# A change to a kernel

A Trainium2 kernel in Tile. Each change is traced through the code before it is run; then its result is given, and at the end why.

## The inputs

From the reference program:

~~~python
D_MODEL = 2048
BATCH = 1
SEQ = 256
DEPTH = 1
NSA_HEADS = 8
NSA_GROUPS = 2
NSA_HPG = NSA_HEADS // NSA_GROUPS
NSA_HD = 128
CMP_LEN = 32
CMP_STRIDE = 16
CMP_HID = 256
SLC_LEN = 64
SLC_TOPK = 16
WINDOW = 512
Q_BLOCK = 128
ML_HEADS = 4
ML_DQK = 128
ML_DV = 256
ML_CHUNK = 64
ML_CONV = 4
D_FF = 5632
FFN_CONV = 3
ALPHA = (2 * DEPTH) ** 0.25
BETA = (8 * DEPTH) ** -0.25
LN_EPS = 1e-5
NEG_INF = -1e30
IN_SIZES = (NSA_HEADS * NSA_HD, 3 * 2 * NSA_GROUPS * NSA_HD, 3 * NSA_HEADS,
            2 * ML_HEADS * ML_DQK, ML_HEADS * ML_DV, 2 * ML_HEADS, ML_HEADS * ML_DV, 2 * D_MODEL)
IN_COLS = (NSA_HEADS * NSA_HD + 3 * 2 * NSA_GROUPS * NSA_HD + 3 * NSA_HEADS
           + 2 * ML_HEADS * ML_DQK + ML_HEADS * ML_DV + 2 * ML_HEADS + ML_HEADS * ML_DV + 2 * D_MODEL)
kernel_name = "nsa_mlstm_convffn_hybrid"
_drawn_inputs = setup_inputs
def setup_inputs(seed: int = 0) -> dict:
    key = jax.random.key(seed)
    ks = jax.random.split(key, 24)
    def nrm(k, shape, scale):
        return jax.random.normal(k, shape, jnp.float32) * scale
    d = D_MODEL
    ml_qk_w = 2 * ML_HEADS * ML_DQK
    f_bias = jnp.linspace(3.0, 6.0, ML_HEADS)[None, :] + nrm(ks[9], (DEPTH, ML_HEADS), 0.1)
    i_bias = nrm(ks[10], (DEPTH, ML_HEADS), 0.1)
    return {
        "x": nrm(ks[0], (BATCH, SEQ, d), 1.0),
        "c": nrm(ks[1], (BATCH, d), 1.0),
        "w_ada": nrm(ks[2], (DEPTH, d, 6 * d), d ** -0.5),
        "b_ada": nrm(ks[3], (DEPTH, 6 * d), 0.01),
        "w_in": nrm(ks[4], (DEPTH, d, IN_COLS), d ** -0.5),
        "cmp_pe": nrm(ks[5], (DEPTH, 2, CMP_LEN, NSA_HD), 0.02),
        "cmp_w1": nrm(ks[6], (DEPTH, 2, CMP_LEN * NSA_HD, CMP_HID), (CMP_LEN * NSA_HD) ** -0.5),
        "cmp_w2": nrm(ks[7], (DEPTH, 2, CMP_HID, NSA_HD), CMP_HID ** -0.5),
        "ml_conv_w": nrm(ks[8], (DEPTH, ML_CONV, ml_qk_w), ML_CONV ** -0.5),
        "ml_conv_b": nrm(ks[11], (DEPTH, ml_qk_w), 0.01),
        "ml_gate_b": jnp.concatenate([i_bias, f_bias], axis=-1),
        "ml_norm_g": 1.0 + nrm(ks[12], (DEPTH, ML_HEADS * ML_DV), 0.02),
        "w_br_nsa": nrm(ks[13], (DEPTH, NSA_HEADS * NSA_HD, d), (NSA_HEADS * NSA_HD) ** -0.5),
        "w_br_ml": nrm(ks[14], (DEPTH, ML_HEADS * ML_DV, d), (ML_HEADS * ML_DV) ** -0.5),
        "w_o": nrm(ks[15], (DEPTH, d, d), BETA * d ** -0.5),
        "w_up": nrm(ks[16], (DEPTH, d, 2 * D_FF), d ** -0.5),
        "ffn_conv_w": nrm(ks[17], (DEPTH, FFN_CONV, D_FF), FFN_CONV ** -0.5),
        "ffn_conv_b": nrm(ks[18], (DEPTH, D_FF), 0.01),
        "w_down": nrm(ks[19], (DEPTH, D_FF, d), BETA * D_FF ** -0.5),
        "ln_g": 1.0 + nrm(ks[20], (DEPTH, 2, d), 0.02),
        "ln_b": nrm(ks[21], (DEPTH, 2, d), 0.01),
    }
def setup_inputs(seed=0):
    import zlib
    import numpy as np
    out = dict(_drawn_inputs(seed))
    spreads = {}
    factors = {'b_ada': 6.782,
     'cmp_pe': 198.59,
     'ml_conv_b': 23.334,
     'ml_norm_g': 92.963,
     'ffn_conv_b': 22.893,
     'ln_b': 3.865}
    for name, (base, spread) in spreads.items():
        noise = np.random.default_rng([zlib.crc32(name.encode()), seed]).standard_normal(out[name].shape)
        drawn = base * np.exp(spread * noise) if base else spread * noise
        out[name] = __import__('jax').numpy.asarray(drawn.astype(out[name].dtype))
    for name, factor in factors.items():
        out[name] = (out[name] * factor).astype(out[name].dtype)
    return out
~~~

## The kernel

This version passes the check below. Parts that the changes do not touch are left out, as marked.

~~~python
from contextlib import ExitStack
import concourse.bass as bass
import concourse.tile as tile
from concourse import mybir
from concourse._compat import with_exitstack
F32 = mybir.dt.float32
F32R = mybir.dt.float32r
AF = mybir.ActivationFunctionType
ALU = mybir.AluOpType
AX = mybir.AxisListType
PSUM = bass.MemoryType.PSUM
P = 128
S = 256
D = 2048
KD = D // P
H, G, HPG, HD = 8, 2, 4, 128
NCMP = 15
CMP_LEN, CMP_STRIDE = 32, 16
MH, MDV = 4, 256
DFF = 5632
KF = DFF // P
ALPHA = 2 ** 0.25
EPS = 1e-5
NEG = -1e30
SCALE = HD ** -0.5
# ... lines 26 to 40 stand in the diff
PTV = 2
YA = 2
ACOLS = 2596
AW = 392
A_MO, A_G, A_IF, A_V, A_MV = 0, 1024, 1048, 1056, 1568
C_ID, C_U, C_CADD, C_C01, C_SEL, C_ONE, C_N = 0, 128, 256, 288, 320, 352, 360
(R_C, R_BADA, R_CW, R_CB, R_PE, R_NG, R_N) = (0, 16, 112, 144, 152, 216, 224)
R_FB, R_FN = 3 * KF, 4 * KF
@with_exitstack
def build(ctx: ExitStack, tc: tile.TileContext, d, out, dbg=None):
# ... lines 51 to 55 left out
    p0 = ctx.enter_context(tc.tile_pool(name="p0", bufs=1))
    wp = ctx.enter_context(tc.tile_pool(name="wp", bufs=1))
    psm = ctx.enter_context(tc.tile_pool(name="psm", bufs=4, space=PSUM))
    psa = ctx.enter_context(tc.tile_pool(name="psa", bufs=4, space=PSUM))
# ... lines 60 to 65 left out
    st0 = p0.tile([P, 4, 6], F32, name="st_0", tag="st", bufs=2)
    msk = p0.tile([P, P], F32, name="msk", tag="t2", bufs=NT2)
    xt = p0.tile([P, 2, D], F32, name="xt", tag="t16")
    ident = cst[:, C_ID:C_ID + P]
    upper = cst[:, C_U:C_U + P]
    ones = cst[:, C_ONE:C_ONE + 1].to_broadcast([P, P])
    sel4 = cst[:, C_SEL:C_SEL + 32]
# ... lines 73 to 78 stand in the diff
        return pool.tile([P, 512], dt, name=name, tag="b")
    def load(src):
        n = src.shape[-1]
        t = wp.tile([P, 1024], F32, name="w", tag="w", bufs=WB[0])
        nc.sync.dma_start(t[:, :n], src)
        return t
    lows = []
    def behind(ins, other):
        tc.add_manual_dep(ins.ins, other.ins.name, mybir.DependencyInfo(
            mybir.DependencyClass.NoSync, mybir.DependencyReason.DATA), reason="order")
    def halves(off=0, offl=None):
        wh = wp.tile([P, 1024 + OFFN], F32R, name="wh", tag="wh", bufs=WB[1])[:, off:off + 1024]
        wl = wp.tile([P, 1024 + OFFN], F32R, name="wl", tag="wl", bufs=WB[2])
        offl = off if offl is None else offl
        return wh, wl[:, offl:offl + 1024]
    def load_split(src, off=0, offl=None):
        n = src.shape[-1]
        t = load(src)
        wh, wl = halves(off, offl)
        nc.scalar.copy(wh[:, :n], t[:, :n])
        lows.append(nc.vector.tensor_sub(wl[:, :n], t[:, :n], wh[:, :n]))
        return wh, wl
    def split_into(t, hi, lo):
        nc.scalar.copy(hi, t)
        nc.vector.tensor_sub(lo, t, hi)
    def mm_b(ps, wh, wl, i, xt, k, start, stop):
        a, b = wh[:, i * P:(i + 1) * P], wl[:, i * P:(i + 1) * P]
        mm(ps, a, xt[:, k, 0, :], start, False)
        mm(ps, a, xt[:, k, 1, :], False, False)
        mm(ps, b, xt[:, k, 0, :], False, stop)
    def mm_a(ps, xt, k, t, wh, wl, start, stop):
# ... lines 110 to 116 stand in the diff
        nc.scalar.activation(s, var, AF.Sqrt, bias=epsc)
        nc.vector.tensor_scalar(v, var, EPS, -0.5, op0=ALU.add, op1=ALU.mult)
        yield
        nc.vector.reciprocal(s, s)
        yield
        if n == 1:
            nc.vector.scalar_tensor_tensor(q, s, v, s, op0=ALU.mult, op1=ALU.mult)
# ... lines 124 to 126 left out
        yield
        nc.vector.scalar_tensor_tensor(out_ap, q, 1.5, s, op0=ALU.add, op1=ALU.mult)
        yield
    def rstd(var, out_ap, n, nm):
        for _ in rstd_steps(var, out_ap, n, nm):
            pass
    cs = t2([P, KD], "cs")
# ... lines 134 to 136 left out
    def load_x(t, c):
        nc.sync.dma_start(xt[:, t, c:c + 1024], d["x"][t * P:(t + 1) * P, c:c + 1024])
    def condition():
# ... lines 140 to 142 left out
        for i in range(4):
            ps = bank(psm, "ps_c")
            for j in range(4):
                nc.tensor.transpose(ps[:, j * P:(j + 1) * P],
                                    cs[:, 4 * i + j:4 * i + j + 1].to_broadcast([P, P]), ident)
            nc.scalar.copy(crow[:, i * 512:(i + 1) * 512], ps)
    def row_sum(t, m, k, i):
        return nc.vector.scalar_tensor_tensor(
            t, t, 1.0, crow[:, i * 1024:(i + 1) * 1024], op0=ALU.mult, op1=ALU.mult,
            accum_out=parts[:, row(m), k, i:i + 1])
    def summed(m, n, k0, k1):
        o, v = modc[:, m:m + n, k0:k1], parts[:, row(m):row(m) + n, k0:k1, :]
        nc.vector.tensor_add(o, v[:, :, :, 0], v[:, :, :, 1])
        nc.vector.tensor_add(o, o, bada[:, m:m + n, k0:k1])
    def ada_chunk(m, k):
        for i in range(2):
            t = load(d["w_ada"][(m * KD + k) * 2 + i])
            def products(t=t, i=i):
                ins = row_sum(t, m, k, i)
                if lows:
                    behind(ins, lows[-1])
            yield products
    def ada_cols(m, n, k0, k1, then=None):
        for k in range(k0, k1):
            for i in range(n):
                for j, products in enumerate(ada_chunk(m + i, k)):
                    if (k, i, j) != (k1 - 1, n - 1, 1):
                        yield products
        def last():
            products()
            summed(m, n, k0, k1)
            if then:
                then()
        yield last
    def ada_rows(m, dst, c):
        yield from ada_cols(m, 1, 8 * c, 8 * c + 8)
        for _ in range(YA):
            yield
        for i in range(2):
            k = 8 * c + 4 * i
            ps = bank(psa, "ps_adar")
            for j in range(4):
                nc.tensor.transpose(ps[:, j * P:(j + 1) * P],
                                    modc[:, m, k + j:k + j + 1].to_broadcast([P, P]), ident)
# ... lines 187 to 192 left out
    class Ticker:
# ... lines 194 to 201 left out
        def tick(self, n):
            self.flush()
            self.credit = self.credit + n if self.q else 0.0
            while self.credit >= 1 and self.q:
                self.credit -= 1
                try:
                    f = next(self.q[0])
                    if f:
                        self.late.append(f)
                except StopIteration:
                    self.q.pop(0)
                    self.credit += 1
        def until(self, ready):
            self.flush()
            while not ready():
                f = next(self.q[0])
                if f:
                    f()
        def drain(self):
            self.flush()
            while self.q:
                run_all(self.q.pop(0))
# ... lines 224 to 226 left out
    pg = gst.enter_context(tc.tile_pool(name="pg", bufs=1))
    def big(name, offset=0):
        t = p0.tile([P, 2 * KD * S + OFFN], F32R, name=name, tag="hT")[:, offset:offset + 2 * KD * S]
        return t.rearrange("p (k a b) -> p k a b", k=KD, a=2)
    hT = big("hT")
    nT = pg.tile([P, KD, S], F32, name="nT", tag="u16")
# ... lines 233 to 237 left out
    def nmr(mv):
        nc.vector.tensor_scalar(mv[:, 1:2], mv[:, 0:1], mv[:, 2:3], -1.0, op0=ALU.mult, op1=ALU.mult)
    def ln_start(st, nm):
        mv = p0.tile([P, 3], F32, name="mv_" + nm, tag="mv", bufs=4)
        nc.vector.bn_aggr(mv[:, 0:2], st)
        steps = rstd_steps(mv[:, 1:2], mv[:, 2:3], 1, nm)
        next(steps)
        return mv, steps
    def ln_aggr(st, nm):
        mv, steps = ln_start(st, nm)
        for _ in steps:
# ... lines 249 to 251 left out
    def normalise(c):
        for t in range(2):
            v = xt[:, t, c * 512:(c + 1) * 512]
            nc.scalar.activation(v, v, AF.Identity, bias=mvx[t][:, 1:2], scale=mvx[t][:, 2:3])
    def turn(p):
        ps = bank(psa, "ps_nT")
        for i in range(2):
            for t in range(2):
                k = 2 * p + i
                nc.tensor.transpose(ps[:, (2 * i + t) * P:(2 * i + t + 1) * P],
                                    xt[:, t, k * P:(k + 1) * P], ident)
        nc.scalar.copy(nT[:, 2 * p:2 * p + 2, :], ps.rearrange("p (a b) -> p a b", a=2))
    def warm(n):
        ps = bank(psa, "ps_warm")
        for _ in range(n):
            nc.tensor.matmul(ps.rearrange("p (a b) -> p a b", a=4), identr,
                             identr[:, None, :].to_broadcast([P, 4, P]), start=True, stop=True)
    moded = [0]
    def modulated(k0, k1):
        tmp = t2([P, 2, S], "hm")[:, :k1 - k0, :]
        for k in range(k0, k1):
            nc.scalar.activation(tmp[:, k - k0, :], nT[:, k, :], AF.Identity,
                                 bias=modc[:, 0, k:k + 1], scale=modc[:, 1, k:k + 1])
        nc.scalar.copy(hT[:, k0:k1, 0, :], tmp)
        return lambda: nc.vector.tensor_sub(hT[:, k0:k1, 1, :], tmp, hT[:, k0:k1, 0, :])
    def modulate_in(k0, k1):
        modulated(k0, k1)()
        moded[0] = k1
    def ada_mod(k0, k1):
        while k0 < k1:
            k = k0 + 1 if k1 - k0 < 3 else k0 + 2
            yield from ada_cols(0, 2, k0, k, lambda k0=k0, k=k: modulate_in(k0, k))
            k0 = k
    gates0 = pg.tile([P, OFFN + 2 * NU0 * 512], F32, name="gates0", tag="gates0")[:, OFFN:]
    gates0 = gates0.rearrange("p (u t n) -> p u t n", u=NU0, t=2)
    ast = ExitStack()
    pa = ast.enter_context(tc.tile_pool(name="pa", bufs=1))
    identr = pa.tile([P, P], F32R, name="identr")
    maskr = pa.tile([P, P], F32R, name="maskr")
    accC = pa.tile([P, 4, S], F32, name="accC", tag="c4")
    KT = pa.tile([P, G, 2, 2, P], F32, name="KT")
    accQ = pa.tile([P, H, S], F32, name="accQ")
    MV1 = MDV + 1
    accM = pa.tile([P, 8, S], F32, name="accM", tag="m8")
# ... lines 296 to 298 left out
    def conv():
        for b in range(8):
            cw = lambda j: prm[:, R_CW + 4 * b + j:R_CW + 4 * b + j + 1]
            y = t2([P, S], "cvt")
            nc.scalar.activation(y, accM[:, b, :], AF.Identity, bias=prm[:, R_CB + b:R_CB + b + 1],
                                 scale=cw(3))
            for j in (2, 1, 0):
                sh = 3 - j
                nc.vector.scalar_tensor_tensor(y[:, sh:], accM[:, b, :S - sh], cw(j), y[:, sh:],
                                               op0=ALU.mult, op1=ALU.add)
            nc.scalar.activation(accM[:, b, :], y, AF.Silu)
    kcT = pa.tile([P, 2, 16], F32, name="kcT")
    vcm = pa.tile([16, 2, P], F32, name="vcm")
    def compress():
        gTs = []
        w2t = t2([P, 2, 2, P], "w2t")
        nc.sync.dma_start(w2t, d["cmp_w2"].rearrange("p (a b c) -> p a b c", a=2, b=2))
        for kv in range(2):
# ... lines 317 to 325 left out
            ps = bank(psa, "ps_hid")
            for i in range(8):
                t = load(d["cmp_w1"][kv * 8 + i])
                for l in range(4):
                    mm(ps[32 * l:32 * l + 32, :256],
                       xe[:, 4 * i + l, :, :].rearrange("p g n -> p (g n)"),
                       t[:, l * 256:(l + 1) * 256], i == 0, i == 7)
                yield
            hp = t2([P, 256], "hp")
            nc.vector.tensor_copy(hp, ps[:, :256])
            ps = bank(psa, "ps_hs")
            for ho in range(2):
                mm(ps[:, ho * 32:(ho + 1) * 32], hp[:, ho * P:(ho + 1) * P], sel4, True, True)
            gt = pa.tile([P, 2, 32], F32, name="gT%d" % kv)
            nc.scalar.activation(gt, ps[:, :64].rearrange("p (a b) -> p a b", a=2), AF.Gelu_apprx_tanh)
            gTs.append(gt)
        ps = bank(psa, "ps_kc")
        for ho in range(2):
            mm(ps[:, :32], w2t[:, 0, ho, :], gTs[0][:, ho, :], ho == 0, ho == 1)
        nc.vector.tensor_copy(kcT, ps[:, :32].rearrange("p (a b) -> p a b", a=2))
        ps = bank(psa, "ps_vc")
        for g in range(2):
            for ho in range(2):
                mm(ps[:16, g * P:(g + 1) * P], gTs[1][:, ho, g * 16:(g + 1) * 16], w2t[:, 1, ho, :],
                   ho == 0, ho == 1)
        nc.vector.tensor_copy(vcm, ps[:16, :2 * P].rearrange("p (a b) -> p a b", a=2))
    def dest_b(i):
# ... lines 353 to 356 left out
        if i < 8:
            return accQ[:, 2 * i - 8:2 * i - 6, :], None
        return accM[:, 2 * i - 16:2 * i - 14, :], None
    def keep_a(gi, c, pss):
        aw = AW if c < 4 else 512
        for t in range(2):
            dst, src = projA[:, t, c * AW:(c + 1) * AW], pss[t][:, :aw]
            if c >= 4:
                dst = mv1[:, t, 2 * c - 8:2 * c - 6, :MDV]
                src = src.rearrange("p (h v) -> p h v", v=MDV)
            if gi == 0:
                nc.scalar.copy(dst, src)
            else:
                nc.vector.tensor_add(dst, src, dst)
    def begin():
        kn = GROUPS[0]
        items = [it for k in range(kn) for it in [(k, m, i) for m in range(2) for i in range(2)] + [(k,)]]
        tiles = []
        def fetch(n):
            for _ in range(n):
                if len(tiles) < len(items):
                    it = items[len(tiles)]
                    tiles.append(load(d["w_in_v"][it[0]] if len(it) == 1 else
                                      d["w_ada"][(it[1] * KD + it[0]) * 2 + it[2]]))
        used = [0]
        def use():
            it, t = items[used[0]], tiles[used[0]]
            used[0] += 1
            if len(it) == 3:
                row_sum(t, it[1], it[0], it[2])
                fetch(1)
                return None
            wh, wl = halves()
            nc.scalar.copy(wh, t)
            def low():
                nc.vector.tensor_sub(wl, t, wh)
                fetch(1)
            return wh, wl, low
        def stats(t, c):
# ... lines 396 to 414 stand in the diff
        stats(1, 1)
        for _ in steps:
            pass
        nmr(mv)
        stats(1, 2)
        stats(1, 3)
        mv, steps = ln_start(st[1], "x1")
        mvx.append(mv)
        use()
# ... lines 424 to 472 stand in the diff
    gb = pa.tile([P, 8], F32, name="gb")
    nc.sync.dma_start(gb, d["ml_gate_b"][0:1, :].to_broadcast([P, 8]))
    gif = pa.tile([P, 2, 8], F32, name="gif")
    sm = pa.tile([P, 8, 2, 4], F32, name="sm")
    lf, mn, fc, uc, mc, em, den, rr = [sm[:, i] for i in range(8)]
    sc8 = pa.tile([P, 3, 16], F32, name="sc8")
    cadd = cst[:, C_CADD:C_CADD + 32].rearrange("p (t n) -> p t n", t=2)
    c01 = cst[:, C_C01:C_C01 + 32].rearrange("p (t n) -> p t n", t=2)
    def gate_steps(misc):
        mT, nT4 = misc[0:4, 0, :], misc[0:4, 2:4, :].rearrange("p a b -> p (a b)")
        Pc = misc[:, 1, :].rearrange("p (t h n) -> p t h n", t=2, h=H)
        Pf = Pc.rearrange("p t h n -> p (t h) n")
# ... lines 485 to 487 left out
        nc.vector.scalar_tensor_tensor(lf, gif[:, :, 4:8], -1.0, gif[:, :, 4:8], op0=ALU.mult, op1=ALU.min)
        nc.scalar.activation(lf, lf, AF.Exp)
        nc.scalar.activation(lf, lf, AF.Ln, bias=1.0)
        nc.vector.tensor_sub(lf, mn, lf)
        nc.scalar.activation(gsig, projA[:, :, A_G:A_G + 24], AF.Sigmoid)
        nc.scalar.activation(so, so, AF.Sigmoid)
        yield
        ps = bank(psa, "ps_F")
        mm(ps[:, 0:4], upper, lf[:, 0, :], True, True)
        mm(ps[:, 4:8], ones, lf[:, 0, :], True, False)
        mm(ps[:, 4:8], upper, lf[:, 1, :], False, True)
# ... lines 499 to 510 stand in the diff
        nc.scalar.activation(Pf, Pf, AF.Exp, scale=SCALE)
        nc.vector.tensor_reduce(sc8[:, 1, :], Pf, axis=AX.X, op=ALU.add)
        nc.vector.reciprocal(sc8[:, 1, :], sc8[:, 1, :])
        nc.vector.tensor_mul(sc8[:, 2, :].rearrange("p (t h) -> p t h", t=2),
# ... lines 515 to 535 stand in the diff
        while True:
            wh, wl = load_split(src[next(tiles)][:, :width * per], off)
            work()
            for i in range(per):
                yield wh[:, i * width:(i + 1) * width], wl[:, i * width:(i + 1) * width]
    wb, wa, wv = (stream(d[n], w, p, o, f) for n, w, p, o, f in (
        ("w_in_b", P, 8, OFFB, 0), ("w_in_a", AW, 2, 0, 0), ("w_in_v", 512, 2, 0, GROUPS[0])))
# ... lines 543 to 549 stand in the diff
                return
            comp.clear()
            tk.tick(rate[0])
        if nxt:
            if gi:
                v = [bank(psm, "ps_a%d" % i) for i in range(4)]
                for k in range(k0, k0 + kn):
                    tk.until(lambda: moded[0] > k)
                    for c in range(2):
                        wh, wl = next(wv)
                        for t in range(2):
                            mm_a(v[2 * c + t], hT, k, t, wh, wl, k == k0, k == k0 + kn - 1)
                for c in range(2):
                    keep_a(gi, 4 + c, v[2 * c:2 * c + 2])
            tk.add(ada_mod(k0 + kn, k0 + kn + GROUPS[gi + 1]))
            rate[0] = SUMS[gi][0]
        for b in range(NBLK):
            if b % 2 == 0:
                ps = bank(psa if nxt and b % 4 == 0 else psm, "ps_b")
            for k in range(k0, k0 + kn):
                wh, wl = next(wb)
                mm_b(ps[:, (b % 2) * S:(b % 2 + 1) * S], wh, wl, 0, hT, k, k == k0, k == k0 + kn - 1)
            if b % 2 == 1:
                dst, kind = dest_b(b // 2)
                src = (ps.rearrange("p (w t k) -> p w t k", w=2, t=2) if kind
                       else ps.rearrange("p (a b) -> p a b", a=2))
                if gi == 0:
                    nc.scalar.copy(dst, src)
                else:
                    nc.vector.tensor_add(dst, src, dst)
                if not nxt and b == 3:
                    comp.append(compress())
                    tk.add(ada_cols(3, 2, 0, KD))
                if not nxt and b == NBLK - 1:
                    conv()
        if nxt:
            rate[0] = SUMS[gi][1]
        for c in range(4 if nxt else 6):
            pss = [bank(psm, "ps_a%d" % t) for t in range(2)]
            aw = AW if c < 4 else 512
            for k in range(k0, k0 + kn):
# ... lines 591 to 597 stand in the diff
                if c == 2:
                    while comp:
                        work()
                    misc = pa.tile([P, 4, S], F32, name="misc", tag="c4")
                    steps = gate_steps(misc)
                    next(steps)
        k0 += kn
        if gi == len(GROUPS) - 2:
            tk.drain()
    dump("hT", hT.bitcast(F32))
    dump("accC", accC)
    dump("accQ", accQ)
    dump("projA", projA)
    def rows_gen(w, i0, tiles, xT, nm):
        pss = [bank(psm, "ps_%s%d" % (nm, t)) for t in range(2)]
        for i in range(tiles):
            wh, wl = load_split(w[i0 + i])
            for j in range(2):
                k = 2 * i + j
                for t in range(2):
                    mm_a(pss[t], xT, k, t, wh[:, j * 512:(j + 1) * 512], wl[:, j * 512:(j + 1) * 512],
                         k == 0, k == 2 * tiles - 1)
            yield
        yield pss
    def rows(w, i0, tiles, xT, rate, nm):
        for pss in rows_gen(w, i0, tiles, xT, nm):
            if pss is None:
                tk.tick(rate)
        return pss
    held = {}
    def fill_gen():
        for u in range(NU0 + NU1):
            for pss in rows_gen(d["w_mg"], u * 8, 8, hT, "mg"):
                if pss is None:
                    yield
            if u < NU0:
                for t in range(2):
                    nc.scalar.copy(gates0[:, u, t, :], pss[t])
            else:
                held[u] = pss
    filler = fill_gen()
    def fill(n):
        for _ in range(n):
            if next(filler, 1) is None:
                tk.tick(RATES[0])
    y_nsaT = pg.tile([P, H, 2, S], F32R, name="y_nsaT", tag="u16")
# ... lines 644 to 653 stand in the diff
        nm = pa.tile([P, 4, 2], F32, name="nm", tag="nm", bufs=2)
        mr = maskr[:, None, :]
        for b in range(2 if t == 0 else 4):
            ps = bank(psa, "ps_s")
            hs = (2 * b, 2 * b + 1) if t == 0 else (b,)
            for i, hh in enumerate(hs):
                h = g * HPG + hh
                n = 256 * (t + 1)
                q = accQ[:, h, t * P:(t + 1) * P]
                mm(ps[:, i * 256:i * 256 + n], q,
                   KT[:, g, 0:t + 1].rearrange("p t w k -> p (t w k)"), True, False)
                o = ps[:, i * 256 + n - 256:i * 256 + n]
                mm(o.rearrange("p (w k) -> p w k", w=2), identr, mr.to_broadcast([P, 2, P]), False, True)
            pt = t2([P, 2, 2, P], "pt")
            Pt.append(pt)
# ... lines 669 to 675 left out
            nc.vector.tensor_scalar(nmb, nmb, -SCALE, None, op0=ALU.mult)
            if t == 0:
                for i in range(2):
                    for w in range(2):
                        nc.scalar.activation(pt[:, i, w, :], src[:, i, w, :], AF.Exp,
                                             bias=nm[:, 2 * b + i, w:w + 1], scale=SCALE,
                                             accum_out=l8[:, 2 * b + i, w:w + 1])
            else:
                for w in range(2):
                    nc.scalar.activation(pt[:, :, w, :], src[:, :, w, :], AF.Exp,
                                         bias=nm[:, b, w:w + 1], scale=SCALE,
                                         accum_out=l8[:, b, w:w + 1])
        nc.vector.reciprocal(l8, l8)
        nc.vector.tensor_mul(l8, l8, gview[:, t, g * HPG:(g + 1) * HPG, 1:3])
        for b, pt in enumerate(Pt):
            if b % PTV == 0:
                if t == 0:
                    sc = l8[:, 2 * b:2 * b + 2, :, None].to_broadcast([P, 2, 2, P])
                else:
                    sc = l8[:, b, None, :, None].to_broadcast([P, 2, 2, P])
                nc.vector.tensor_tensor(pt, pt, sc, op=ALU.mult)
                continue
# ... lines 698 to 707 stand in the diff
        blocks = [(tt, w) for tt in range(t + 1) for w in range(2)] + [None]
        late = None
        for i, blk in enumerate(blocks):
            n = P if blk else 16
            ps = bank(psa, "ps_pT")
            for hh in range(HPG):
                if blk is None:
                    src = Pc[:, t, g * HPG + hh, :]
                else:
                    src = Pt[hh // 2][:, hh % 2, blk[1], :] if t == 0 else Pt[hh][:, blk[0], blk[1], :]
                nc.tensor.transpose(ps[:n, hh * P:(hh + 1) * P], src, ident)
            pT = t2([P, 512], "pT")
# ... lines 720 to 724 left out
            late = lambda v=v, pT=pT, n=n, i=i: mm(psy, v, pT[:n], i == 0, i == len(blocks) - 1)
            yield
        late()
        src = psy.rearrange("p (h k) -> p h k", h=HPG)
        hi = y_nsaT[:, g * HPG:(g + 1) * HPG, 0, t * P:(t + 1) * P]
        nc.scalar.copy(hi, src)
        nc.vector.tensor_sub(y_nsaT[:, g * HPG:(g + 1) * HPG, 1, t * P:(t + 1) * P], src, hi)
    stm = pa.tile([P, MH, 2, 6], F32, name="stm")
    mvm = pa.tile([P, MH, 2, 2], F32, name="mvm")
    def ml_weights(h):
        ps = bank(psa, "ps_w")
        mm(ps[:, :384], ident[0:4, h:h + 1].to_broadcast([4, P]), nT4[:, :384], True, False)
        mm(ps.rearrange("p (a b) -> p a b", a=2)[:, :, :P], maskr,
           identr[:, None, :].to_broadcast([P, 2, P]), False, True)
        W = t2([P, 384], "W%d" % h)
        nc.scalar.activation(W[:, :256], ps[:, :256], AF.Exp, bias=uc[:, 0, h:h + 1])
        nc.scalar.activation(W[:, 256:384], ps[:, 256:384], AF.Exp, bias=uc[:, 1, h:h + 1])
        ps = bank(psa, "ps_S")
        mm(ps[:, 0:256], accM[:, 4 + h, 0:P], accM[:, h, :], True, True)
        mm(ps[:, 256:384], accM[:, 4 + h, P:S], accM[:, h, P:S], True, True)
        nc.vector.scalar_tensor_tensor(W, ps[:, :384], SCALE, W, op0=ALU.mult, op1=ALU.mult)
        return W
    def ml_num(h, W):
        pn = [bank(psa, "ps_n") for _ in range(2)]
        mm(pn[0][:, :MV1], W[:, 0:P], mv1[:, 0, h], True, True)
        mm(pn[1][:, :MV1], W[:, P:2 * P], mv1[:, 0, h], True, False)
        mm(pn[1][:, :MV1], W[:, 2 * P:3 * P], mv1[:, 1, h], False, True)
        for t in range(2):
            nc.scalar.copy(num[:, h, t], pn[t][:, :MDV])
            nc.vector.tensor_copy(den[:, t, h:h + 1], pn[t][:, MDV:MV1])
        for t in range(2):
            nc.vector.bn_stats(stm[:, h, t, :], num[:, h, t, :])
            nc.vector.bn_aggr(mvm[:, h, t, :], stm[:, h, t, :])
    def ml_norm():
        nc.vector.scalar_tensor_tensor(rr, den, -1.0, den, op0=ALU.mult, op1=ALU.max)
        nc.vector.tensor_tensor(rr, rr, em, op=ALU.max)
        nc.vector.reciprocal(rr, rr)
        vr = pa.tile([P, 2, 4], F32, name="vr")
        rs = pa.tile([P, 2, 4], F32, name="rs2")
        nc.vector.tensor_mul(vr, rr, rr)
        nc.vector.tensor_mul(vr, vr, mvm[:, :, :, 1].rearrange("p h t -> p t h"))
        rstd(vr.rearrange("p t h -> p (t h)"), rs.rearrange("p t h -> p (t h)"), 8, "ml")
# ... lines 767 to 778 stand in the diff
            for t in range(2):
                nc.tensor.transpose(ps[:, (2 * c + t) * P:(2 * c + t + 1) * P],
                                    num[:, h, t, c * P:(c + 1) * P], ident)
        for c in range(2):
            ng = prm[:, R_NG + 2 * h + c:R_NG + 2 * h + c + 1]
            src, hi = ps[:, c * S:(c + 1) * S], y_mlT[:, 2 * h + c, 0, :]
            nc.scalar.activation(hi, src, AF.Copy, scale=ng)
            nc.vector.scalar_tensor_tensor(y_mlT[:, 2 * h + c, 1, :], src, ng, hi,
                                           op0=ALU.mult, op1=ALU.subtract)
    Ws, Pts = [], {}
    def probs(g, t):
        Pts[g, t] = nsa_probs(g, t)
    def outs(g, t):
# ... lines 792 to 801 stand in the diff
        probs(0, 0)
        fill(2)
        num = pa.tile([P, MH, 2, MDV], F32, name="num", tag="m8")
        for h in range(MH):
# ... lines 806 to 826 stand in the diff
    dump("y_mlT", y_mlT.bitcast(F32))
    ast.close()
    mst = ExitStack()
    pm = mst.enter_context(tc.tile_pool(name="pm", bufs=1))
    g1 = pm.tile([P, D], F32, name="g1")
    for c in (1, 0):
        tk.add(ada_rows(2, g1, c), True)
    mgT = pm.tile([P, KD, 2, S], F32R, name="mgT")
    def turn_merged(c, tmps):
        for t in range(2):
            ps = bank(psa, "ps_mT")
            for i in range(4):
                nc.tensor.transpose(ps[:, i * P:(i + 1) * P], tmps[t][:, i * P:(i + 1) * P], ident)
            src = ps.rearrange("p (i s) -> p i s", i=4)
            hi, lo = [mgT[:, 4 * c:4 * c + 4, h, t * P:(t + 1) * P] for h in range(2)]
            nc.scalar.copy(hi, src)
            nc.vector.tensor_sub(lo, src, hi)
    def sigmoids(dst, src):
        for t in range(2):
            nc.scalar.activation(dst[t], src[t], AF.Sigmoid)
        return dst
    gts = ExitStack()
    pgt = gts.enter_context(tc.tile_pool(name="pgt", bufs=1))
    def gate_tiles():
        return [pgt.tile([P, 512], F32, name="gt", tag="gt", bufs=6) for _ in range(2)]
# ... lines 852 to 854 left out
    for c in MORD:
        both = []
        for kind, yT in ((1, y_mlT), (0, y_nsaT)):
# ... lines 858 to 863 left out
            else:
                gt = gate_tiles()
                sigmoids(gt, rows(d["w_mg"], u * 8, 8, hT, RATES[1], "mg"))
# ... lines 867 to 872 left out
            both.append(gt)
# ... lines 874 to 879 left out
    def load_x():
        for t in range(2):
            nc.sync.dma_start(xz[:, t, :], d["x"][t * P:(t + 1) * P, :])
    def load_ln(dst, i):
        nc.sync.dma_start(dst[:, 0, :], d["ln_g"][i:i + 1, :].to_broadcast([P, D]))
        nc.sync.dma_start(dst[:, 1, :], d["ln_b"][i:i + 1, :].to_broadcast([P, D]))
    def residual_steps(ps, t, c0, cn, grow, first, st):
        tmp = t2([P, 512], "zt")[:, :cn]
        z = xz[:, t, c0:c0 + cn]
        nc.vector.tensor_mul(tmp, ps[:, :cn], grow[:, c0:c0 + cn])
        yield
        if first:
            nc.vector.scalar_tensor_tensor(z, z, ALPHA, tmp, op0=ALU.mult, op1=ALU.add)
        else:
            nc.vector.tensor_add(z, z, tmp)
        yield
# ... lines 896 to 901 left out
        for _ in g:
# ... lines 903 to 905 left out
    def proj_rows(xT, kn, w, base, grow, first, st, hold, rate, nm, hooks=(), defer=False):
        n = 0
        hooks = dict(hooks)
        for c in range(3):
            pss = [bank(psm, "ps_%s%d" % (nm, t)) for t in range(2)]
            for i in range(kn // 2):
                wh, wl = load_split(w[base + n])
# ... lines 913 to 924 left out
        for c in range(2):
            c0 = 1536 + 256 * c
            pss = [bank(psm, "ps_%s%d" % (nm, t)) for t in range(2)]
            for k0 in range(0, kn, 4):
                m = min(4, kn - k0)
                keep = hold(c, k0, m) if hold else None
                if keep:
                    t_ = load(w[base + n])
                    wh, wl = keep
                    v = t_[:, :m * 256].rearrange("p (k n) -> p k n", k=m)
                    split_into(v, wh, wl)
                else:
                    wh, wl = load_split(w[base + n], OFFA)
                    wh, wl = (x[:, :m * 256].rearrange("p (k n) -> p k n", k=m) for x in (wh, wl))
# ... lines 939 to 975 left out
    def merged():
        turn_late()
        gts.close()
        pools.append(pxs.enter_context(tc.tile_pool(name="px", bufs=1)))
    fins = proj_rows(mgT, KD, d["w_o"], 0, g1, True, st, hold_o, RATES[2], "o",
                     ((2, merged), (4, load_x), (12, lambda: load_ln(lnr, 0)), (22, tk.drain)), True)
# ... lines 982 to 1025 left out
        nc.scalar.activation(junk, z, AF.Square, bias=sq[:, 8:9], accum_out=sq[:, 4 + n:5 + n])
# ... lines 1027 to 1054 left out
    def modulate(t, g):
        tmp = t2([P, 4, P], "hm")
        for ps, k0, n, on in turned[t, g]:
            for i in range(n):
                k = k0 + i
                src, dst = ps[:, i * P:(i + 1) * P], tmp[:, k % 4, :]
# ... lines 1061 to 1063 left out
                else:
                    nc.scalar.activation(dst, src, AF.Identity, bias=modc[:, 3, k:k + 1],
                                         scale=modc[:, 4, k:k + 1])
# ... lines 1067 to 1069 left out
    def low(t, g):
        o = h2T[:, 4 * g:4 * g + 4, :, t * P:(t + 1) * P]
        nc.vector.tensor_sub(o[:, :, 1, :], turned.pop((t, g)), o[:, :, 0, :])
# ... lines 1073 to 1077 left out
        for _ in range(n):
            mm(b[:, :P], zero[:, :P], zero[:, :P], False, False)
    with tc.manual_schedule(engines={mybir.EngineType.DVE, mybir.EngineType.Activation,
# ... lines 1081 to 1175 left out
        for i in range(4, 6):
            wl = wp.tile([P, 1024 + OFFN], F32R, name="wl", tag="wl", bufs=WB[2])
# ... lines 1178 to 1193 left out
    def up(j, value=None):
        ps = bank(psm, "ps_up")
        for b in range(2) if value is None else (1,):
            for hf in range(2):
                wh, wl = load_split(d["w_up"][j * 4 + b * 2 + hf], *PLACE)
# ... lines 1199 to 1206 left out
        nc.scalar.activation(av, a, AF.Identity, bias=ffn[:, R_FB + j:R_FB + j + 1], scale=fw(2))
# ... lines 1208 to 1246 left out
    scale = t2([P, P], "scale")
    with tc.manual_schedule(engines={mybir.EngineType.DVE, mybir.EngineType.Activation}):
        run(fins[1]())
        mv, steps = ln_start(st3[1], "o1")
# ... lines 1251 to 1288 left out
def pack(inputs):
# ... lines 1290 to 1311 left out
    fc = np.zeros((P, R_FN), np.float32)
# ... lines 1313 to 1331 left out
    k0 = 0
    for kn in GROUPS:
# ... lines 1334 to 1372 left out
~~~

## The check

Each version is built for the chip and then run in the instruction-level simulator with its race detector on. The run must end, and the outputs must be finite and agree with the reference within bounds. A version can fail by a data race, a semaphore race, a deadlock, NaN or inf, wrong values, a read of memory that it has not written, or a refusal by the build. The simulator fills memory that was never written with NaN and refuses most reads of bytes that still belong to an earlier tile. Tile gives a tile its slot at its first write; tiles of one tag take their slots in the order in which the code first writes them, while other ready work may be reordered; a deadlock over slots is found when the kernel is built.

## Change 1, to the kernel above

~~~diff
--- before.py
+++ after.py
@@ -26,15 +26,15 @@
 NBLK = 24
 NDOWN = 3 * 11 + 2 * 6
 NEV = 100
-GROUPS = (3, 4, 5, 4)
+GROUPS = (2, 4, 5, 5)
 GR1 = 1.0
-SUMS = ((1.0, 0.8), (0.9, 0.7), (0.7, 0.6))
+SUMS = ((1.15, 0.85, 0), (0.95, 0.75, 1.5), (0.85, 0.8, 1.0))
 UR = 0.5
 NT2 = 8
 RATES = (1.0, 0.7, 0.55)
 WB = (7, 4, 4)
 NU0, NU1 = 4, 1
-WARM = (6, 6, 8)
+WARM = (20, 8)
 OFFB, OFFA, OFFN = 16, 48, 64
 PLACE = (16, 48)
 MORD = (0, 2, 1, 3)
@@ -73,6 +73,7 @@
     qsel = cst[:, C_SEL:C_SEL + 1]
     def mm(o, lhsT, rhs, start, stop):
         return nc.tensor.matmul(o, lhsT, rhs, start=start, stop=stop)
+    between = []
     def t2(shape, name, dt=F32):
         return p0.tile(shape, dt, name=name, tag="t2", bufs=NT2)
     def bank(pool, name, dt=F32):
@@ -110,7 +111,10 @@
         xh, xl = xt[:, k, 0, t * P:(t + 1) * P], xt[:, k, 1, t * P:(t + 1) * P]
         mm(ps, xh, wh, start, False)
         mm(ps, xh, wl, False, False)
-        return mm(ps, xl, wh, False, stop)
+        ins = mm(ps, xl, wh, False, stop)
+        if between:
+            behind(between.pop(0)(), ins)
+        return ins
     def rstd_steps(var, out_ap, n, nm):
         t = p0.tile([P, 3, 8], F32, name="rs_" + nm, tag="rs", bufs=4)
         v, s, q = t[:, 0, :n], t[:, 1, :n], t[:, 2, :n]
@@ -396,19 +400,18 @@
             nc.vector.bn_stats(st[t][:, c, :], xt[:, t, c * 512:(c + 1) * 512])
         st = [p0.tile([P, 4, 6], F32, name="st_x%d" % t, tag="st", bufs=2) for t in range(2)]
         nc.sync.dma_start(prm, d["prm"])
-        load_x(0, 0)
         nc.sync.dma_start(cst, d["cst"])
-        for t, c in ((0, 1024), (1, 0), (1, 1024)):
-            load_x(t, c)
+        for t in range(2):
+            for c in (0, 1024):
+                load_x(t, c)
         fetch(4)
         nc.sync.dma_start(msk, d["msk"])
         fetch(WB[0] - 4)
         condition()
-        stats(0, 0)
-        stats(0, 1)
+        warm(WARM[0])
         nc.vector.tensor_copy(identr, ident)
-        stats(0, 2)
-        stats(0, 3)
+        for c in range(4):
+            stats(0, c)
         mv, steps = ln_start(st[0], "x0")
         mvx.append(mv)
         stats(1, 0)
@@ -424,49 +427,47 @@
         for _ in steps:
             pass
         nmr(mv)
-        for c in range(1):
-            normalise(c)
-        for p in range(2):
-            turn(p)
-        warm(WARM[0])
+        normalise(0)
+        turn(0)
+        warm(WARM[1])
         for _ in range(3):
             use()
         v = [bank(psm, "ps_a%d" % i) for i in range(4)]
-        for k in range(kn):
-            summed(0, 2, k, k + 1)
-            if k == 0:
-                nc.vector.tensor_copy(maskr, msk)
-            low = modulated(k, k + 1)
-            last = k == kn - 1
-            wh, wl, low_w = use()
-            if not last:
-                use()
-            else:
-                low_w()
-            low()
-            if not last:
-                use()
-                low_w()
+        def products(k, wh, wl):
             for c in range(2):
                 for t in range(2):
                     mm_a(v[2 * c + t], hT, k, t, wh[:, c * 512:(c + 1) * 512], wl[:, c * 512:(c + 1) * 512],
-                         k == 0, last)
-            if not last:
-                normalise(1 + k)
-                for p in (2 + 2 * k, 3 + 2 * k):
-                    turn(p)
-                warm(WARM[1 + k])
-                for _ in range(2):
-                    use()
+                         k == 0, k == kn - 1)
+        summed(0, 2, 0, 1)
+        low = modulated(0, 1)
+        wh, wl, low_w = use()
+        use()
+        low()
+        use()
+        low_w()
+        products(0, wh, wl)
+        normalise(1)
+        use()
+        use()
+        nc.vector.tensor_copy(maskr, msk)
+        summed(0, 2, 1, 2)
+        wh, wl, low_w = use()
+        low = modulated(1, 2)
+        low_w()
+        low()
+        products(1, wh, wl)
         for c in range(2):
             keep_a(0, 4 + c, v[2 * c:2 * c + 2])
-        normalise(3)
-        for p in (6, 7):
-            turn(p)
         moded[0] = kn
     E = mybir.EngineType
     with tc.manual_schedule(engines={E.PE, E.DVE, E.Activation, E.SP}):
         begin()
+    turn(1)
+    for c in range(1, 4):
+        if c > 1:
+            normalise(c)
+        for p in (2 * c, 2 * c + 1):
+            turn(p)
     gsig = pa.tile([P, 2, 24], F32, name="gsig")
     gview = gsig.rearrange("p t (h b) -> p t h b", b=3)
     so = projA[:, :, A_MO:A_MO + 1024]
@@ -499,12 +500,29 @@
         nc.vector.tensor_copy(fc, ps[:, :8].rearrange("p (a b) -> p a b", a=2))
         nc.vector.tensor_sub(uc, gif[:, :, 0:4], fc)
         yield
-        ps = bank(psa, "ps_sc")
+        pc = bank(psa, "ps_sc")
         for t in range(2):
             for h in range(H):
-                mm(ps[:, (t * H + h) * 16:(t * H + h + 1) * 16], accQ[:, h, t * P:(t + 1) * P],
-                   kcT[:, h // HPG, :], True, True)
-        nc.vector.tensor_tensor(Pc, ps[:, :256].rearrange("p (t h n) -> p t h n", t=2, h=H),
+                between.append(lambda t=t, h=h: mm(
+                    pc[:, (t * H + h) * 16:(t * H + h + 1) * 16], accQ[:, h, t * P:(t + 1) * P],
+                    kcT[:, h // HPG, :], True, True))
+        yield
+        ps = bank(psa, "ps_uT")
+        for t in range(2):
+            nc.tensor.transpose(ps[:4, t * P:(t + 1) * P], uc[:, t, :], ident)
+        uT = t2([4, S], "uT")
+        nc.vector.tensor_copy(uT, ps[:4, :S])
+        nc.vector.tensor_tensor_scan(mT, uT, uT, 0.0, op0=ALU.max, op1=ALU.max)
+        yield
+        ps = bank(psa, "ps_mc")
+        for t in range(2):
+            nc.tensor.transpose(ps[:, t * 4:(t + 1) * 4], mT[:, t * P:(t + 1) * P], ident[:4, :4])
+        nc.vector.tensor_add(mc, fc, ps[:, :8].rearrange("p (a b) -> p a b", a=2))
+        nc.scalar.activation(em, mc, AF.Exp, scale=-1.0)
+        nc.vector.tensor_scalar(nT4[:, :S], mT, -1.0, None, op0=ALU.mult)
+        nc.vector.tensor_scalar(nT4[:, S:S + P], mT[:, P:], -1.0, None, op0=ALU.mult)
+        yield
+        nc.vector.tensor_tensor(Pc, pc[:, :256].rearrange("p (t h n) -> p t h n", t=2, h=H),
                                 cadd[:, :, None, :].to_broadcast([P, 2, H, 16]), op=ALU.add)
         nc.vector.tensor_reduce(sc8[:, 0, :], Pf, axis=AX.X, op=ALU.max)
         nc.vector.tensor_tensor(Pf, Pf, sc8[:, 0, :, None].to_broadcast([P, 16, 16]), op=ALU.subtract)
@@ -515,21 +533,6 @@
                              sc8[:, 1, :].rearrange("p (t h) -> p t h", t=2), gview[:, :, :, 0])
         nc.vector.tensor_tensor(Pc, Pc, c01[:, :, None, :].to_broadcast([P, 2, H, 16]), op=ALU.mult)
         nc.vector.tensor_tensor(Pf, Pf, sc8[:, 2, :, None].to_broadcast([P, 16, 16]), op=ALU.mult)
-        yield
-        ps = bank(psa, "ps_uT")
-        for t in range(2):
-            nc.tensor.transpose(ps[:4, t * P:(t + 1) * P], uc[:, t, :], ident)
-        uT = t2([4, S], "uT")
-        nc.vector.tensor_copy(uT, ps[:4, :S])
-        nc.vector.tensor_tensor_scan(mT, uT, uT, 0.0, op0=ALU.max, op1=ALU.max)
-        yield
-        ps = bank(psa, "ps_mc")
-        for t in range(2):
-            nc.tensor.transpose(ps[:, t * 4:(t + 1) * 4], mT[:, t * P:(t + 1) * P], ident[:4, :4])
-        nc.vector.tensor_add(mc, fc, ps[:, :8].rearrange("p (a b) -> p a b", a=2))
-        nc.scalar.activation(em, mc, AF.Exp, scale=-1.0)
-        nc.vector.tensor_scalar(nT4[:, :S], mT, -1.0, None, op0=ALU.mult)
-        nc.vector.tensor_scalar(nT4[:, S:S + P], mT[:, P:], -1.0, None, op0=ALU.mult)
         yield
     def stream(src, width, per, off=0, first=0):
         tiles = iter(range(first, src.shape[0]))
@@ -543,7 +546,7 @@
     k0 = 0
     for gi, kn in enumerate(GROUPS):
         nxt = gi < len(GROUPS) - 1
-        rate = [GR1]
+        rate = [SUMS[gi][2] if gi < len(SUMS) else GR1]
         comp = []
         def work():
             if comp and next(comp[0], 1) is None:
@@ -591,7 +594,7 @@
                 wh, wl = next(wa if c < 4 else wv)
                 for t in range(2):
                     mm_a(pss[t][:, :aw], hT, k, t, wh, wl, k == k0, k == k0 + kn - 1)
-                if not nxt and c in (3, 4) and (k - k0) % 2:
+                if not nxt and (c, k) == (3, k0 + 1):
                     next(steps)
             keep_a(gi, c, pss)
             if not nxt:
@@ -644,10 +647,10 @@
     y_mlT = p0.tile([P, 8, 2, S], F32R, name="y_mlT", tag="t16")
     nT4 = misc[0:4, 2:4, :].rearrange("p a b -> p (a b)")
     Pc = misc[:, 1, :].rearrange("p (t h n) -> p t h n", t=2, h=H)
-    nev = [0]
+    nev, done = [0], [None, None]
     def evac(dst, src):
         nev[0] += 1
-        (nc.vector.tensor_copy if nev[0] % NEV == 0 else nc.scalar.copy)(dst, src)
+        done[0] = (nc.vector.tensor_copy if nev[0] % NEV == 0 else nc.scalar.copy)(dst, src)
     def nsa_probs(g, t):
         Pt = []
         l8 = pa.tile([P, 4, 2], F32, name="l8", tag="l8", bufs=2)
@@ -698,10 +701,11 @@
             for w in range(2):
                 if t == 0:
                     for i in range(2):
-                        nc.scalar.activation(pt[:, i, w, :], pt[:, i, w, :], AF.Copy,
-                                             scale=l8[:, 2 * b + i, w:w + 1])
+                        done[1] = nc.scalar.activation(pt[:, i, w, :], pt[:, i, w, :], AF.Copy,
+                                                       scale=l8[:, 2 * b + i, w:w + 1])
                 else:
-                    nc.scalar.activation(pt[:, :, w, :], pt[:, :, w, :], AF.Copy, scale=l8[:, b, w:w + 1])
+                    done[1] = nc.scalar.activation(pt[:, :, w, :], pt[:, :, w, :], AF.Copy,
+                                                   scale=l8[:, b, w:w + 1])
         return Pt
     def nsa_out(g, t, Pt):
         psy = bank(psa, "ps_y")
@@ -767,12 +771,13 @@
         nc.vector.tensor_mul(rs, rs, rr)
         nc.vector.scalar_tensor_tensor(vr, rs, -1.0, mvm[:, :, :, 0].rearrange("p h t -> p t h"),
                                        op0=ALU.mult, op1=ALU.mult)
-        for h in range(MH):
+        def head(h, other):
             for t in range(2):
-                nc.scalar.activation(num[:, h, t, :], num[:, h, t, :], AF.Identity,
-                                     bias=vr[:, t, h:h + 1], scale=rs[:, t, h:h + 1])
+                behind(nc.scalar.activation(num[:, h, t, :], num[:, h, t, :], AF.Identity,
+                                            bias=vr[:, t, h:h + 1], scale=rs[:, t, h:h + 1]), other)
                 nc.vector.tensor_mul(num[:, h, t, :], num[:, h, t, :],
                                      so[:, t, h * MDV:(h + 1) * MDV])
+        return head
     def ml_out(h):
         ps = bank(psa, "ps_yT")
         for c in range(2):
@@ -792,10 +797,14 @@
         for _ in nsa_out(g, t, Pts.pop((g, t))):
             fill(1)
     with tc.manual_schedule(engines={mybir.EngineType.PE}):
+        next(steps)
+        fill(1)
+        next(steps)
         fill(2)
+        next(steps)
+        fill(1)
         for _ in steps:
             pass
-        fill(2)
         for h in range(MH):
             Ws.append(ml_weights(h))
             fill(1)
@@ -806,21 +815,28 @@
             ml_num(h, Ws[h])
             if h % 2:
                 fill(h // 2 + 1)
-        ml_norm()
+        head = ml_norm()
         probs(0, 1)
         fill(3)
         outs(0, 0)
+        for h in range(2):
+            head(h, done[0])
         probs(1, 0)
         fill(2)
+        for h in range(2, 4):
+            head(h, done[1])
         outs(0, 1)
-        for h in range(2):
-            ml_out(h)
+        fill(1)
         probs(1, 1)
-        fill(2)
+        fill(1)
+        ml_out(0)
+        fill(1)
+        ml_out(1)
         outs(1, 0)
-        for h in range(2, 4):
-            ml_out(h)
-        fill(2)
+        fill(1)
+        ml_out(2)
+        fill(1)
+        ml_out(3)
         outs(1, 1)
         fill(8 * (NU0 + NU1))
     dump("y_nsaT", y_nsaT.bitcast(F32))
~~~

### Trace

1. Hunks in order.
- Constants: `GROUPS` becomes (2, 4, 5, 5), `SUMS` gains a third column, and `WARM` has two entries.
- `between` list: new. `mm_a` pops one closure per call and adds an order edge.
- `begin`: x loads reordered. `warm(WARM[0])` now stands directly after `condition()`. The loop over k is unrolled for two k. `turn(1)` and later turns move outside the manual schedule.
- `gate_steps`: the 16 score matmuls go to bank `pc` through `between`. The uT and mc steps move ahead of the Pc softmax.
- Group loop: the rate start value comes from `SUMS`, and `next(steps)` runs once at (3, k0+1).
- `evac`/`nsa_probs`: `done` records instructions.
- `ml_norm`: returns `head`, called per head with an order edge.
- Final PE block: a new interleave of `steps`, `fill`, `head` and `ml_out`.

2. Constants. 2+4+5+5 = 16 = KD. `SUMS` has three rows, and `SUMS[gi][0]` and `[1]` are read only under `nxt`, gi 0 to 2. The start rate for gi = 3 falls to `GR1`. `WARM` is indexed 0 and 1 in the printed lines. `wv` starts at `GROUPS[0]` = 2, which matches the two w_in_v tiles that `begin` consumes. Indices agree.

3. `begin` item count. With kn = 2 the list has 2 × 5 = 10 items: 0..3 are ada of k 0, 4 is weight 0, 5..8 are ada of k 1, 9 is weight 1. The `use()` before the hunk takes 0. `for _ in range(3)` takes 1, 2, 3. `summed(0, 2, 0, 1)` follows, so its four parts exist. `wh, wl, low_w = use()` takes item 4, of length 1, so a triple returns. Two plain uses take 5 and 6, and the pair after `normalise(1)` takes 7 and 8. `summed(0, 2, 1, 2)` has its four parts, and item 9 is again a triple. All ten are used, each under the right k.

4. Slots of tag w: 7 are fetched first. Items 0, 1 and 2 each call `fetch(1)` after `row_sum`, which brings tiles 7, 8 and 9 into the slots of 0, 1 and 2, whose readers precede. Later fetches find no items. No cycle.

5. Which columns of nT are ready? `normalise(0)` covers columns 0 to 511. `turn(0)` writes k = 0 and 1, which is all that `modulated(0, 1)` and `modulated(1, 2)` read. Afterwards `turn(1)` gives k 2, 3, with its columns normalised in step c = 0. `normalise(1)` inside `begin` serves turns 2 and 3, and c = 2, 3 each normalise and turn two more. All eight pairs are written before `ada_mod(2, 6)` is ticked in the group loop. This holds.

6. The moved warm. Its matmul reads `identr` twice: as stationary operand, and as moving operand through `identr[:, None, :].to_broadcast([P, 4, P])`. Who writes `identr`? It is declared by `identr = pa.tile([P, P], F32R, name="identr")`. The only printed writer is `nc.vector.tensor_copy(identr, ident)` in `begin`. The new order is:
`condition()`
`warm(WARM[0])`
`nc.vector.tensor_copy(identr, ident)`.
So 20 matmuls are traced, and held in program order on PE by the manual schedule, ahead of the first write.

7. Could something earlier fill it? In `condition` the printed transposes use `ident`, a view of `cst`, which is another tile. Lines 140 to 142 and 296 to 298 are unseen. The latter stand where `projA` and `mv1` must be made, since the printed code uses both without showing their tiles. The passing code had all `warm` calls after the copy, so it needed no earlier writer. No printed line closes the question.

8. Could the copy still run first? The dependency tracker works from the order of trace. The copy, traced later, becomes a write after the reads, so it must wait for the warm matmuls rather than precede them. `identr` has no data at that moment. In the simulator its bytes are the NaN fill, or belong to no tile yet. The result in `ps_warm` is never read, so outputs would not carry the NaN. The read itself is still a read of unwritten memory, which the check refuses. The second `warm(WARM[1])` comes after the copy and is sound.

9. `maskr`: `nc.vector.tensor_copy(maskr, msk)` now sits after `normalise(1)`. Its readers in `nsa_probs` and `ml_weights` come much later. `msk` holds one of 8 slots of t2 a little longer, with only the `hm` tiles printed beside it. This closes.

10. `between` count. The first yield of `gate_steps` is reached at c == 2, the second at (3, k0+1). In the PE block `next(steps)` queues 16 closures. Each filler tile runs 2 × 2 = 4 `mm_a` calls, so 4 closures pop. `fill(1)`, `fill(2)`, `fill(1)` pop 4 + 8 + 4 = 16. Only then does `for _ in steps` reach the add that reads `pc[:, :256]`. The closures call `mm`, not `mm_a`, so no recursion occurs. All columns are written.

11. Accumulation in `pc`: each of the 16 products has start and stop both True on its own 16 columns. By the Trainium skill's PSUM page a first matmul clears bits, not data, so an earlier slice keeps its values. `pc` takes one of four psa banks, while `ps_uT` and `ps_mc` follow one after the other. The filler uses psm. No slot cycle appears.

12. `mT`, `nT4` and `em` now come before Pc. They use rows 0 and 2 to 3 of `misc`, while Pc uses row 1, so the reordering is disjoint. `ml_weights` reads `nT4` after `steps` is exhausted.

13. `head(h, done[0])` comes after `outs(0, 0)`. `evac` is the printed setter of `done[0]`; its call lies in the left-out lines 720 to 724. `done[1]` is set in `nsa_probs` for odd b. Heads 0 and 1 precede `ml_out(0)` and `ml_out(1)`, and heads 2 and 3 precede their own. The edges point from older instructions to later ones, so there is no cycle.

14. Weighing. The slot, index and order changes elsewhere close. The one open access is the first warm reading `identr` before its sole printed write. It is certain on every schedule and comes at the very start of the run. The builder might instead refuse a read of a tile without a slot, which is less likely to be the reported form. The forecast is a read of unwritten memory.

Verdict before the run: it reads memory that it has not written, or goes out of bounds (chance of passing: 6 in 100).

### Result

The version read memory that it had not written, or went out of bounds.

~~~text
RuntimeError: Attempt to read data for sbuf tensor identr_87 (id: 18) accessed memory that's uninitialized
~~~

## Trying a fix

Step 6 found this fault. The tensor `identr_87` in the message is the `identr` that `warm(WARM[0])` reads before `nc.vector.tensor_copy(identr, ident)`. The repair must put that copy first; swapping the two lines keeps the early warm, and the printed `maskr` readers already follow their copy.

~~~diff
--- before.py
+++ after.py
@@ -409,6 +409,6 @@
         fetch(WB[0] - 4)
         condition()
+        nc.vector.tensor_copy(identr, ident)
         warm(WARM[0])
-        nc.vector.tensor_copy(identr, ident)
         for c in range(4):
             stats(0, c)
~~~

The copy is now traced before all 20 matmuls of `warm(WARM[0])`, so each waits for a full `identr`. Its source `ident` lies in `cst`, whose load is issued before `condition()`, which already reads it. No tile, bank or slot count changes, and no cycle arises between PE and DVE. The remaining risk is a second fault in the new `between` or `head` ordering that the stop near the start hid. Chance of passing: 88 in 100.

The patched version passed the check.

The run confirms that putting the copy before `warm(WARM[0])` removes the refused read and that the rest of change 1 passes the check with it; the patched version was not run on a chip. It cures the fault: the 20 matmuls now depend on the write of their operand. Given up is only the warm's freedom to start before that copy. No run tested the `between` or `head` hunks alone.

## Why change 1 failed

The deciding rule, that the operands of a plain matmul must be written before it reads them even when the result is dropped, comes from the check. Before the change the copy came after `stats(0, 1)` and every printed `warm` call followed it, which protected these lines.

On a chip the early warm would multiply leftover bytes. By the code, `ps_warm` is never read, and the printed groups that take a psa bank begin with a start matmul or a transpose. By the skill's PSUM page such a first matmul overwrites. The copy would still land before the later uses of `identr`. So only the checker objects; no chip run shows it.

The trace in hindsight. Step 6 decided it, with step 8 adding that the later copy must wait behind the reads; both hold. Step 12 is false on one tile: "`mT`, `nT4` and `em` now come before Pc. They use rows 0 and 2 to 3 of `misc`". `em` is a slice of `sm`, not of `misc`; its conclusion of no overlap stands. Step 9 leaves out `cs`, which is also printed as a t2 tile; the pass found no slot trouble there. Recounted and right: 10 items, 16 closures against 4 + 8 + 4 pops. Step 7 left open whether unseen lines fill `identr`; the message settles that none had done so before the read. Step 13 leaned on left-out lines 720 to 724 for the call of `evac`. The patched version passed, so no second fault was hidden from the check.

To carry over. When a warm-up or filler call is moved earlier, find the first write of each operand it reads, even if its result is never used. A dependency tracker that follows trace order places a later write behind the read.
